# A change to a kernel

A Trainium2 kernel in Tile. Each change is traced through the code before it is run; then its result is given, and at the end why.

## The inputs

From the reference program:

~~~python
D_MODEL = 1024
BATCH = 1
SEQ = 2048
DEPTH = 1
DEC_BATCH = 8
DEC_SEQ = 4
PAST_LEN = 16384
PAGE_SIZE = 128
POOL_WIDTH = D_MODEL // 2
POOL_WINDOWS = (2, 4, 8, 16)
POOL_GROUPS = len(POOL_WINDOWS)
POOL_GROUP_DIM = POOL_WIDTH // POOL_GROUPS
POOL_HIST = max(POOL_WINDOWS) - 1
SSM_WIDTH = D_MODEL // 2
SSM_GROUP_DIM = 16
SSM_GROUPS = SSM_WIDTH // SSM_GROUP_DIM
SSM_STATE = 64
DT_MIN = 0.001
DT_MAX = 0.1
N_BRANCHES = 2
IN_WIDTH = POOL_WIDTH + SSM_WIDTH + N_BRANCHES * D_MODEL
D_FF = -(-8 * D_MODEL // (3 * 256)) * 256
RMS_EPS = 1e-6
kernel_name = 'hybrid_pool_s5_gated_decoder_step'
~~~

The reference program's inputs, by name, type and shape:

~~~text
x_prompt: float32 [1, 2048, 1024]
x_sample: float32 [8, 4, 1024]
state_pool: float32 [1, 8, 15, 512]
state_ssm_re: float32 [1, 8, 32, 64]
state_ssm_im: float32 [1, 8, 32, 64]
norm_mix: float32 [1, 1024]
w_in: float32 [1, 1024, 3072]
pool_w: float32 [1, 4, 128, 128]
pool_scale: float32 [1, 512]
ssm_a_re: float32 [1, 32, 64]
ssm_a_im: float32 [1, 32, 64]
ssm_log_dt: float32 [1, 32]
ssm_b_re: float32 [1, 32, 64, 16]
ssm_b_im: float32 [1, 32, 64, 16]
ssm_c_re: float32 [1, 32, 16, 64]
ssm_c_im: float32 [1, 32, 16, 64]
ssm_d: float32 [1, 512]
glu_w: float32 [1, 512, 512]
glu_b: float32 [1, 512]
w_branch_pool: float32 [1, 512, 1024]
w_branch_ssm: float32 [1, 512, 1024]
w_out: float32 [1, 1024, 1024]
norm_ffn: float32 [1, 1024]
ffn_w_gate: float32 [1, 1024, 2816]
ffn_w_up: float32 [1, 1024, 2816]
ffn_w_down: float32 [1, 2816, 1024]
norm_final: float32 [1024]
~~~

## The kernel

This version passes the check below. Parts that the changes do not touch are left out, as marked.

~~~python
from contextlib import ExitStack
from functools import partial
import concourse.bass as bass
import concourse.tile as tile
from concourse import mybir
from concourse._compat import with_exitstack
from concourse.masks import make_identity
F32 = mybir.dt.float32
F16 = mybir.dt.float16
BF16 = mybir.dt.bfloat16
I32 = mybir.dt.int32
AF = mybir.ActivationFunctionType
OP = mybir.AluOpType
# ... lines 14 to 20 left out
NT = NP_ + NS
D = 1024
KB = D // 128
# ... lines 24 to 27 left out
SUBC = [(i * 256, 256) for i in range(7)] + [(1792, 288)]
XR = [(0, 256), (256, 256), (512, 256), (768, 272)]
BLK = [(i * 128, 128) for i in range(16)] + [(2048, 32)]
class Env:
    pass
def pow2(E, b, n=1, tag="pw", lo=1e-30, hi=1e30):
# ... lines 34 to 40 left out
def split(E, hi, lo, x, s):
    E.nc.scalar.activation(hi, x, AF.Copy, scale=s)
    E.nc.vector.scalar_tensor_tensor(lo, x, s, hi, op0=OP.mult, op1=OP.subtract)
def rstd_of(E, ss, n, w=128):
# ... lines 45 to 51 left out
    for _ in range(3):
# ... lines 53 to 58 left out
        nc.vector.scalar_tensor_tensor(y, a, 1.5, y, op0=OP.add, op1=OP.mult)
    return y
def absmax(E, x, n=1, out=None):
    nc = E.nc
    m = E.small.tile([128, 2], F32, tag="am", name="am")
    nc.vector.tensor_reduce(m[:, 0:1], x, axis=AX.X, op=OP.max, apply_absolute_value=True)
    nc.gpsimd.partition_all_reduce(m[:, 1:2], m[:, 0:1], 128, RMAX)
    return m[:, 1:2]
def pow2_root(E, x, junk, ps, f):
# ... lines 68 to 78 stand in the diff
        nc.tensor.matmul(p[:, 256:257], E.ones, m[:1, 1:2], start=True, stop=True)
        top = p[:, 256:257]
    yield
    nc.vector.tensor_scalar(m[:, 2:3], top, 1e-36, 1e36, op0=OP.max, op1=OP.min)
    nc.vector.tensor_scalar(m[:, 3:4].bitcast(I32), m[:, 2:3].bitcast(I32), 1, None, op0=OP.logical_shift_right)
    nc.vector.tensor_scalar(m[:, 4:5].bitcast(I32), m[:, 3:4].bitcast(I32), 127 << 22, None, op0=OP.add)
    yield pow2(E, m[:, 4:5], 1, "pz")
def bcast_row(E, pool, t, n, name, bufs=None):
    r = pool.tile([128, n], F32, name=name, bufs=bufs)
    E.nc.sync.dma_start(r, bass.AP(tensor=t.tensor, offset=t.offset, ap=[[0, 128], [1, n]]))
    return r
def mm3(nc, q, ah, al, bh, bl, first, last):
    nc.tensor.matmul(q, ah, bh, start=first, stop=False)
    nc.tensor.matmul(q, ah, bl, start=False, stop=False)
    nc.tensor.matmul(q, al, bh, start=False, stop=last)
# ... lines 94 to 99 left out
def put_part(E, ps, eng, part, w, dst, n0, tag):
# ... lines 101 to 103 left out
    eng(dst[:, :, n0:n0 + w], p[:, :, :w])
class Win:
    def __init__(self, E, ctx, w_in, g):
        self.E, self.w = E, w_in
# ... lines 108 to 112 left out
        self.raw = ctx.enter_context(E.tc.tile_pool(name="wraw", bufs=2))
        self.wp = ctx.enter_context(E.tc.tile_pool(name="wpart", bufs=3))
        self.R, self.W = {}, {}
    def load(self, c, half=None):
        if c not in self.R:
            self.R[c] = self.raw.tile([128, KB, 256], F32, name="wr")
        n = slice(0, 256) if half is None else slice(half * 128, half * 128 + 128)
        w = self.w[:, c * 256:(c + 1) * 256].rearrange("(k p) f -> p k f", p=128)
        self.E.nc.sync.dma_start(self.R[c][:, :, n], w[:, :, n])
    def prep(self, c, ps=None, half=None):
        E, nc, t = self.E, self.E.nc, self.R[c]
        if c not in self.W:
            self.W[c] = [self.wp.tile([128, KB, 256], F16, name="w" + v) for v in "hl"] + [[None, None]]
# ... lines 126 to 134 stand in the diff
        nc.vector.tensor_scalar(cc[:, 0:1], inv, 1.0 / SX, None, op0=OP.mult)
        nc.vector.tensor_scalar(cc[:, 1:2], inv, 0.5 / SX, None, op0=OP.mult)
        for i in range(2):
            if half is None or half == i:
                cs[i] = cc
        for k in range(KB):
            if k % 4 == 0:
                yield
            split(E, wh[:, k, n], wl[:, k, n], t[:, k, n], gs[:, k:k + 1])
        yield
    def mm(self, ps, c, cb, xh, xl, n0, w):
        wh, wl, cc = self.W[c]
        q = ps.tile([128, 512], F32, name="mm", tag="mm", bufs=4)
        f, n = slice(cb * 128, cb * 128 + 128), slice(n0, n0 + w)
        for k in range(KB):
            mm3(self.E.nc, q[:, :w], wh[:, k, f], wl[:, k, f], xh[:, k, n], xl[:, k, n], k == 0, k == KB - 1)
        return q, cc[cb]
def norm_in(E, ps, win, x_p, x_s, xh, xl, u_d, s5):
    nc, tc = E.nc, E.tc
    with ExitStack() as ctx:
        ld = ctx.enter_context(tc.tile_pool(name="xld", bufs=5))
        wk = ctx.enter_context(tc.tile_pool(name="xwk", bufs=2))
        X = {}
# ... lines 158 to 166 left out
        win.load(2, 0)
        win.load(2, 1)
        load(1)
        load(2)
        win.load(3)
        load(3)
        def norm(bs):
            w = BLK[bs[0]][1]
            ss = E.small.tile([128, len(bs)], F32, tag=f"ss{len(bs)}", name="ss")
            for i, b in enumerate(bs):
# ... lines 177 to 183 left out
            for i, b in enumerate(bs):
                hi, lo = norm_parts(E, wk, X.pop(b), w, rs[:w, i:i + 1])
                n0 = BLK[b][0]
                T[b] = [partial(put_part, E, ps, nc.scalar.copy, hi, w, xh, n0, "tp"),
                        partial(put_part, E, ps, nc.vector.tensor_copy, lo, w, xl, n0, "s5")]
                yield
        nl = [4]
        T = {}
        def loads_to(b):
            while nl[0] <= min(b, 16):
                load(nl[0])
                nl[0] += 1
        def put(b):
            for f in T.pop(b):
                f()
# ... lines 199 to 210 stand in the diff
        step(w)
        step(g)
        step(w)
        step(g)
# ... lines 215 to 246 stand in the diff
                s5.loads()
            if p == 3:
                win.load(0)
            if p == 5:
                win.load(1)
            if p == 6:
                wp = win.prep(0)
            f = [f for b in nb for f in T.pop(b)] if p else []
# ... lines 255 to 281 stand in the diff
            q, cc = win.mm(ps, c, cb, xh, xl, n0, w)
            o = wk.tile([128, 512], F32, name="go", bufs=3)
            if c < 2:
                dst = u_d[512 + c * 256 + cb * 128:640 + c * 256 + cb * 128]
                nc.scalar.activation(o[:, :w], q[:, :w], AF.Copy, scale=cc[:, 0:1])
# ... lines 287 to 293 stand in the diff
HD = 16
SP = 64
NC = NP_ // L
UC = NC + 16
YC = NC + 8
def tt(E, o, a, b, op):
    E.nc.vector.tensor_tensor(o, a, b, op=op)
def exp_f32(E, pool, x, n, tag):
    nc = E.nc
# ... lines 303 to 317 left out
def sincos_f32(E, pool, x, n):
# ... lines 319 to 341 left out
    for i, (f, o) in enumerate(((s, c), (c, s))):
# ... lines 343 to 355 left out
class S5:
    def __init__(self, E, ctx, ps, w, u_d, y_d, outs):
        self.E, self.ctx, self.ps, self.w, self.u_d, self.y_d, self.outs = E, ctx, ps, w, u_d, y_d, outs
    def loads(self):
        E, nc, w = self.E, self.E.nc, self.w
        K = self.ctx.enter_context(E.tc.tile_pool(name="s5k", bufs=1, side="right", reuse_waits="tile"))
        self.K = K
        n = NG + NG // 2
        P = K.tile([128, 2, L + 1, n], F32, name="pw5")
# ... lines 365 to 367 left out
        BT = K.tile([128, 2, NG, HD], F32, name="bt")
        CT = K.tile([128, 2, NG, HD], F32, name="ct")
        self.dv = dv = K.tile([128, NG], F32, name="dv")
        PV = K.tile([128, 2, L, NG], F32, name="pv5")
# ... lines 372 to 381 left out
        for i, nm in enumerate(("ssm_a_re", "ssm_a_im")):
# ... lines 383 to 387 left out
        BA = s.tile([128, NG, HD], F32, name="ba")
        BB = s.tile([128, NG, HD], F32, name="bb")
# ... lines 390 to 392 left out
        for i, nm in enumerate(("ssm_c_re", "ssm_c_im")):
# ... lines 394 to 397 left out
        for i, nm in enumerate(("state_ssm_re", "state_ssm_im")):
# ... lines 399 to 401 left out
        nc.sync.dma_start(dv[112:128], w["ssm_d"].rearrange("o (g h) -> h (o g)", h=HD))
        self.L = ld, an, BA, BB, bn, cn, sn
    def bload(self, v):
        bn = self.l.tile([NG, 2, SP * HD], F32, name="bn")
        for i, nm in enumerate(("ssm_b_re", "ssm_b_im")):
            self.E.nc.sync.dma_start(bn[:, (i + v) % 2], self.w[nm].rearrange("o g p h -> (o g) (p h)"))
        return bn
    def btr(self, bn, dst):
        p = self.ps.tile([128, 512], F32, name="mm", tag="s5", bufs=2)
        src = bn.rearrange("g r (p h) -> g h (r p)", h=HD)
        for h in range(HD):
            self.E.nc.tensor.transpose(p[:, h * NG:(h + 1) * NG], src[:, h], self.E.id32[:NG, :NG])
        self.E.nc.vector.tensor_copy(dst.rearrange("p g h -> p h g"), p.rearrange("p (h g) -> p h g", g=NG))
    def setup(self):
        E, nc, w, ps = self.E, self.E.nc, self.w, self.ps
        n = NG + NG // 2
        P, EL, S0, S0P, BT, CT, PV = self.P, self.EL, self.S0, self.S0P, self.BT, self.CT, self.PV
        ld, an, BA, BB, bn, cn, sn = self.L
        with self.lx, E.tc.tile_pool(name="s5s", bufs=1, side="right", reuse_waits="tile") as s:
# ... lines 421 to 467 left out
            for j in range(L):
                nc.vector.tensor_copy(PV[:, :, j], P[:, :, L - 1 - j, :NG])
                if j % 4 == 3:
                    yield
            nc.vector.tensor_copy(EL[:, 0:2, 0], P[:, :, L, NG:])
# ... lines 473 to 485 left out
            tb = s.tile([128, NG, HD], F32, name="tb")
            crb = cr[:, :, None].to_broadcast([128, NG, HD])
            cib = ci[:, :, None].to_broadcast([128, NG, HD])
            for i, (x, y, op) in enumerate(((BA, BB, OP.add), (BB, BA, OP.subtract))):
# ... lines 490 to 509 left out
    def pools(self):
        E = self.E
        self.mats = self.ctx.enter_context(E.tc.tile_pool(name="s5m", bufs=1, side="right", reuse_waits="tile"))
        self.wk = self.ctx.enter_context(E.tc.tile_pool(name="s5w", bufs=1, side="right", reuse_waits="tile"))
        self.M = {}
    def outer(self, o, p, b):
        nc = self.E.nc
        t5 = self.mats.tile([128, 8, L, HD], F32, name="t5")
        for i, x in ((0, o), (1, t5)):
            nc.vector.tensor_tensor(x.rearrange("p g j h -> p j g h"), p[:, i][:, :, :, None].to_broadcast([128, L, 8, HD]),
                                    b[:, i][:, None].to_broadcast([128, L, 8, HD]), op=OP.mult)
        f = "p g j h -> p (g j h)"
        nc.vector.tensor_tensor(o.rearrange(f), o.rearrange(f), t5.rearrange(f), op=OP.add)
    def vmat(self, un):
        E, nc, ps, mp = self.E, self.E.nc, self.ps, self.mats
        G = slice(un * 8, un * 8 + 8)
        VT = mp.tile([128, 8, L, HD], F32, name="vt", tag="vt")
        self.outer(VT, self.PV[:, :, :, G], self.BT[:, :, G])
        yield 2 if un < 3 else 1
        V = mp.tile([128, 8, 128], F32, name="v5")
        for h in range(2):
            p = ps.tile([128, 512], F32, name="mm", tag="s5", bufs=2)
            for g in range(4):
                nc.tensor.transpose(p[:, g * 128:(g + 1) * 128], VT[:, h * 4 + g].rearrange("p j h -> p (j h)"), E.id32)
            nc.scalar.copy(V[:, h * 4:h * 4 + 4].rearrange("p g m -> p (g m)"), p)
        p = ps.tile([128, 512], F32, name="mm", tag="s5", bufs=2)
        for g in range(8):
            nc.tensor.matmul(p[:, g * HD:(g + 1) * HD], VT[:, g].rearrange("p j h -> p (j h)"),
                             self.CT[:, 0, un * 8 + g], start=True, stop=True)
        M = mp.tile([128, 8, HD], F32, name="m5")
        nc.scalar.copy(M.rearrange("p g h -> p (g h)"), p[:, :128])
        dd = mp.tile([128, 8, HD], F32, name="dd")
        hi = slice(96, 128)
# ... lines 543 to 558 stand in the diff
        self.outer(O, self.P[:, :, 1:, G], self.CT[:, :, G])
        self.M[un] = (T, O)
        yield 0
    def load(self, un):
        E, nc = self.E, self.E.nc
        U = self.wk.tile([128, 8, UC], F32, name="u5", bufs=2)
        self.U[un] = U
        o = self.u_d.offset + un * 128 * NT
        src = lambda c, n: bass.AP(tensor=self.u_d.tensor, offset=o + c, ap=[[NT, HD], [HD * NT, 8], [1, n]])
        nc.gpsimd.memset(U[64:128, :, NC:NC + 8], 0.0)
        nc.gpsimd.memset(U[0:64, :, NC + 8:], 0.0)
        for j in range(L):
            nc.sync.dma_start(U[HD * j:HD * j + HD, :, 0:NC], src(j * NC, NC))
            if j < 4:
                nc.sync.dma_start(U[HD * j:HD * j + HD, :, NC:NC + 8], src(NP_ + 8 * j, 8))
                nc.sync.dma_start(U[64 + HD * j:64 + HD * j + HD, :, NC + 8:], src(NP_ + 8 * j, 8))
    def states(self, un):
        E, nc, ps, wk = self.E, self.E.nc, self.ps, self.wk
        V, U = self.M[un][0], self.U[un]
        R = [wk.tile([128, 4, UC], F32, name=f"r{i}") for i in range(2)]
        for g in range(8):
            p = ps.tile([128, 512], F32, name="mm", tag="s5", bufs=2)
# ... lines 581 to 587 stand in the diff
        for r in range(4):
            er, ei, en = (self.EL[:, v, k, un * 4 + r:un * 4 + r + 1] for v in range(3))
            for i in range(2):
                nc.vector.scalar_tensor_tensor(o[i][:, r], x[i][:, r], er, a[i][:, r], op0=OP.mult, op1=OP.add)
            for i, e2 in ((0, en), (1, ei)):
                nc.vector.scalar_tensor_tensor(o[i][:, r], x[1 - i][:, r], e2, o[i][:, r], op0=OP.mult, op1=OP.add)
    def scan(self, un, R):
        E, nc, wk = self.E, self.E.nc, self.wk
        pr = slice(un * 4, un * 4 + 4)
# ... lines 597 to 599 left out
        for i, (x, y, op) in enumerate(((s0r, s0i, OP.subtract), (s0i, s0r, OP.add))):
# ... lines 601 to 603 left out
            tt(E, self.fin[:, i, 1:, pr], q[:, 2], R[i][:, :, NC + 8:].rearrange("p r b -> p b r"), OP.add)
        sl = lambda a, b, st: [R[i][:, :, a:b:st] for i in range(2)]
# ... lines 606 to 630 left out
    def outputs(self, un, a):
        E, nc, ps, wk = self.E, self.E.nc, self.ps, self.wk
        pr = slice(un * 4, un * 4 + 4)
        T, O = self.M.pop(un)
        U = self.U.pop(un)
        S = wk.tile([128, 8, YC], F32, name="st5")
        nc.gpsimd.memset(S[:, :, 0:1], 0.0)
        nc.scalar.copy(S[:, :, NC:], self.S0[:, un * 8:un * 8 + 8])
        for i in range(2):
# ... lines 640 to 646 stand in the diff
            nc.tensor.matmul(p[:, :YC], T[:, g].rearrange("p t h -> p (t h)"), U[:, g, :YC], start=True, stop=False)
            nc.tensor.matmul(p[:, :YC], O[:, g].rearrange("p t h -> p (t h)"), S[:, g], start=False, stop=True)
            nc.scalar.copy(Y[:, g], p[:, :YC])
            if g % 4 == 3:
                yield
        nc.vector.tensor_reduce(self.ymx[:, un:un + 1], Y.rearrange("p g c -> p (g c)"), axis=AX.X, op=OP.max,
                                apply_absolute_value=True)
        o = self.y_d.offset + un * 128 * NT
        dst = lambda c, n: bass.AP(tensor=self.y_d.tensor, offset=o + c, ap=[[NT, HD], [HD * NT, 8], [1, n]])
        for t in range(L):
            nc.sync.dma_start(dst(t * NC, NC), Y[HD * t:HD * t + HD, :, 0:NC])
            if t < 4:
                nc.sync.dma_start(dst(NP_ + 8 * t, 8), Y[HD * t:HD * t + HD, :, NC:])
        yield
    def finish(self):
        E, nc, ps, wk = self.E, self.E.nc, self.ps, self.wk
# ... lines 663 to 667 left out
        nc.scalar.copy(o[:, :256], p[:, :256])
        nc.scalar.copy(o[:16, 256:], p[:16, 256:])
# ... lines 670 to 676 left out
    def run(self):
# ... lines 678 to 680 left out
        for un in range(4):
            R = self.states(un)
# ... lines 683 to 687 left out
            yield from self.scan(un, R)
            yield from self.outputs(un, R)
# ... lines 690 to 694 left out
class FFN:
    P = {1: (0, 0), 2: (1, 1), 3: (6, 2), 4: (2, 3), 5: (3, 4), 6: (4, 5), 7: (5, 6)}
    def __init__(self, E, ctx, cf, f_d, fs, inv_hn, kf, wg, wu, wd):
        self.E, self.f_d, self.fs, self.inv_hn, self.kf = E, f_d, fs, inv_hn, kf
        self.wg, self.wu, self.wd = wg, wu, wd
        self.raw = ctx.enter_context(E.tc.tile_pool(name="fraw", bufs=1, side="right", reuse_waits="tile"))
# ... lines 701 to 703 left out
        self.R, self.W, self.C = {}, {}, {}
# ... lines 705 to 707 left out
    def load(self, i):
# ... lines 709 to 711 left out
        for nm, w in (("gr", self.wg), ("ur", self.wu)):
            r = self.raw.tile([128, KB, 128], F32, name=nm)
            nc.sync.dma_start(r, w[:, c].rearrange("(k p) f -> p k f", p=128))
            t.append(r)
        self.R[i] = t
# ... lines 717 to 720 left out
    def stat(self, i, d):
        E, nc = self.E, self.E.nc
        m = E.small.tile([128, 6], F32, tag="fm", name="fm")
        for j, t in enumerate((*(t.rearrange("p k f -> p (k f)") for t in self.R[i]), d)):
# ... lines 725 to 734 left out
        s, inv = pow2(E, b, 4, "pf", 2.0 ** -48, 1e18)
# ... lines 736 to 738 left out
        tt(E, c[:, 2:3], s[:, 0:1], inv[:, 1:2], OP.mult)
        nc.vector.tensor_scalar(c[:, 3:4], c[:, 2:3], -1.0, None, op0=OP.mult)
        nc.vector.tensor_scalar(c[:, 6:8], inv[:, 0:2], self.inv_hn, 4.0, op0=OP.mult, op1=OP.mult)
# ... lines 742 to 745 left out
        E, nc = self.E, self.E.nc
# ... lines 747 to 752 left out
    def prep(self, i):
        E, nc, c = self.E, self.E.nc, self.C[i]
        g, u = self.R.pop(i)
        f = "p k f -> p (k f)"
        a11, a12, a21, a22 = (t[:, k:k + 4].rearrange(f) for t in (g, u) for k in (0, 4))
        W = self.wp.tile([128, 2, 7, 512], F16, name="W")
        self.W[i] = W
        S = [self.cmb().rearrange("p (j n) -> p j n", j=2) for j in range(2)]
        s1, s2, s3, s4 = (t[:, j] for t in S for j in range(2))
        src = {0: (slice(0, 2), g.rearrange(f), c[:, 0:1]), 3: (slice(3, 5), S[0].rearrange(f), c[:, 1:2]),
               5: (slice(5, 7), S[1].rearrange(f), c[:, 1:2]), 2: (slice(2, 3), a22, c[:, 1:2])}
        def hi(k):
            o, x, s = src[k]
            nc.scalar.activation(W[:, 0, o].rearrange(f), x, AF.Copy, scale=s)
        def lo(k):
            o, x, s = src[k]
            o = [W[:, v, o].rearrange(f) for v in range(2)]
            nc.vector.scalar_tensor_tensor(o[1], x, s, o[0], op0=OP.mult, op1=OP.subtract)
        hi(0)
        tt(E, s1, a21, a22, OP.add)
        nc.vector.scalar_tensor_tensor(s2, a11, c[:, 3:4], s1, op0=OP.mult, op1=OP.add)
        yield
        hi(3)
        lo(0)
        yield
        nc.vector.scalar_tensor_tensor(s3, a11, c[:, 2:3], a21, op0=OP.mult, op1=OP.subtract)
        nc.vector.scalar_tensor_tensor(s4, a12, c[:, 2:3], s2, op0=OP.mult, op1=OP.subtract)
        hi(2)
        yield
        lo(2)
        hi(5)
        if i + 1 < NF:
            self.load(i + 1)
        yield
        lo(3)
        yield
        lo(5)
    def work(self, i):
        yield from self.prep(i + 1)
# ... lines 792 to 800 left out
    def tick(self):
        if self.bg is not None:
            next(self.bg, None)
    def part(self, i, r, first):
        E, nc, tmp = self.E, self.E.nc, self.tmp
# ... lines 806 to 809 left out
        bank = lambda: (self.px.tile([128, 512], F32, name="pa", bufs=2) if first else
                        self.ps.tile([128, 512], F32, name="p", bufs=6))[:, :w]
        def mm(q, p, begin, end):
            a, b = self.P[p]
            for k in range(4):
                ka = slice(k * 128, k * 128 + 128)
                for v, (x, y) in enumerate(((0, 0), (0, 1), (1, 0))):
                    nc.tensor.matmul(q, W[:, x, a, ka], X[b][:, y, k, :w], start=begin and k == v == 0,
                                     stop=end and k == 3 and v == 2, skip_group_check=True)
        def gate(g, nm):
            t = T(nm)
            nc.scalar.activation(t, g, AF.Tanh, scale=c[:, 4:5])
            nc.scalar.activation(t, t, AF.Identity, scale=c[:, 5:6], bias=c[:, 5:6])
# ... lines 823 to 833 left out
        nc.scalar.copy(p1, x)
        y = bank()
        mm(y, 5, True, False)
        nc.scalar.copy(p5, y)
        self.tick()
        mm(x, 6, False, False)
        nc.scalar.copy(u, x)
# ... lines 841 to 844 left out
        nc.scalar.copy(v, x)
# ... lines 846 to 857 left out
    def flush(self, i, g):
        s, j = divmod(i, 2 * NJ) if i < 2 * NJ else (1, i - 2 * NJ)
        self.E.nc.sync.dma_start(self.f_d[s][4 * g:4 * g + 4, :, j].rearrange("b p h n -> p b h n"), self.F[i % 2][g])
    def up(self, ctx, cf, X, F):
        E, nc = self.E, self.E.nc
# ... lines 863 to 866 left out
        for _ in self.prep(0):
            pass
        X[0] = []
        for j, src in enumerate(self.x_d):
            t = xp.tile([128, 2, 4, 256], F16, name=f"x0{j}")
            nc.sync.dma_start(t, src)
            X[0].append(t)
        self.tm2 = pool(cf, "ftm2", 2)
        self.ps = pool(cf, "fps", 2, space=PSUM)
        n = NF - 2
        with E.tc.manual_schedule(engines=IN_ORDER):
            for i in range(n):
                self.bg = self.work(i)
                for j, r in enumerate((1, 2, 3, 0)):
                    self.part(i, r, i == 0 and r in (1, 2))
                    if j == 2:
                        self.flush(i, 1)
                for _ in self.bg:
                    pass
                self.flush(i, 0)
        self.bg = None
        for j, (i, r) in enumerate(((n, 1), (n, 2), (n + 1, 2), (n + 1, 1), (n, 3), (n, 0), (n + 1, 3), (n + 1, 0))):
# ... lines 889 to 891 left out
            if j == 0:
                for _ in self.bg:
                    pass
                self.begin()
            if j > 3:
                self.flush(i, r // 2)
# ... lines 898 to 908 left out
        E, nc = self.E, self.E.nc
# ... lines 910 to 919 left out
    def wload(self, j):
        nc = self.E.nc
        t = []
        for c, nm in enumerate(("gr", "ur")):
# ... lines 924 to 926 left out
            t.append(r)
        self.R[j] = t
    def piece(self, j, w):
        return self.B[j][0] if w == 0 else self.B[j][(w + 1) // 2][:, (w + 1) % 2]
    def wprep(self, j):
        E, nc = self.E, self.E.nc
        (r0, r1), s = self.R.pop(j), self.sd[:, 0, 2 * j:2 * j + 1]
# ... lines 934 to 945 left out
        split(E, b[:, 0], b[:, 1], r0[:, 0], s)
        nc.gpsimd.tensor_tensor(Ta[:, 1], r0[:, 1], r0[:, 0], op=OP.subtract)
        nc.gpsimd.tensor_tensor(Tb[:, 1], r1[:, 1], r0[:, 1], op=OP.subtract)
# ... lines 949 to 960 left out
    def asplit(self, n):
        if n >= len(SEQ):
            return
        E, nc = self.E, self.E.nc
        k, A = SEQ[n][3], self.A.pop(n)
# ... lines 966 to 974 left out
        for x, o in ((A[:, :k, :, 0].rearrange("p a c n -> p c a n"), slice(0, 2)), (a22, 2), (S, slice(3, 7))):
            nc.scalar.copy(Q[:, 0, o][..., :k, :], x)
            tt(E, Q[:, 1, o][..., :k, :], x, Q[:, 0, o][..., :k, :], OP.subtract)
        self.aload(n + 3)
    def hload(self, s, b):
        if s < 2:
            self.H[s, b] = [self.xp.tile([128, 2, 512], F32, name=f"xq{3 + 2 * (b % 2) + i}") for i in range(2)]
            for i, h in enumerate(self.H[s, b]):
# ... lines 983 to 985 left out
    def down(self, ctx, gfin_d, yp, ys):
        E, nc = self.E, self.E.nc
        pool = lambda nm, b, **k: ctx.enter_context(E.tc.tile_pool(name=nm, bufs=b, reuse_waits="tile", **k))
        self.wx, wk = pool("wx", 5), pool("dwk", 1)
        self.ps = pool("dps", 8, space=PSUM)
        self.S = lambda: wk.tile([128, D], F32, name="S")
        self.yp, self.ys, self.wk = yp, ys, wk
# ... lines 993 to 995 left out
        for s in range(2):
            for b in range(8):
                nb = (s, b + 1) if b < 7 else (s + 1, 0)
                q = {p: self.ps.tile([128, 512], F32, name="pd") for p in self.ORDER}
                for g, (j, k) in enumerate(SETS[s]):
# ... lines 1001 to 1007 left out
                    if g == 0:
                        self.hload(*nb)
# ... lines 1010 to 1012 left out
                    Q = self.Q.pop(n - 1)
# ... lines 1014 to 1017 left out
                    for p in self.ORDER:
                        a, w = self.P[p]
                        for A, i, o in items:
                            W = self.piece(i, w)
# ... lines 1022 to 1028 left out
                if (s, b) == (0, 0):
                    f = self.fs.rearrange("p k h n -> p k (h n)")
                    nc.scalar.copy(fx[:, :, :NS], f)
# ... lines 1032 to 1035 left out
    def join(self, s, b, q):
        E, nc, K = self.E, self.E.nc, self.K[:, 1:2]
        h = self.H.pop((s, b))
# ... lines 1039 to 1044 left out
        nc.scalar.activation(p1, q[1], AF.Copy, scale=K)
# ... lines 1046 to 1048 left out
        nc.scalar.activation(p5, q[5], AF.Copy, scale=K)
# ... lines 1050 to 1067 left out
    def norm(self, h, b, w, order=(0, 1), halves=False):
        E, nc = self.E, self.E.nc
        ss = E.small.tile([128, 2], F32, tag="ss2", name="ss")
        for o in order:
# ... lines 1072 to 1083 left out
    def sample(self, s, fx):
        E, nc, K = self.E, self.E.nc, self.K[:, 1:2]
        q = self.ps.tile([128, KB, 2, NS], F32, name="pd")
        for e in range(KB):
# ... lines 1088 to 1090 left out
            for x, (W, k) in enumerate(items):
                first, end = x == 0, x == len(items) - 1
                for v in ((1, 0) if end else (0, 1)):
                    nc.tensor.matmul(q[:, e, 0] if v else q[:, e].rearrange("p v n -> p (v n)"), W[:, v, ec],
                                     fx[:, k, :NS] if v else fx[:, k], start=first and v == 0, stop=end and v == 0)
        t = self.wk.tile([128, KB, NS], F32, name=f"hs{s}")
        nc.scalar.activation(t, q[:, :, 0], AF.Copy, scale=K)
# ... lines 1098 to 1106 left out
        E, nc, t, h = self.E, self.E.nc, self.hs, self.hx
# ... lines 1108 to 1126 left out
class Pool:
    def __init__(self, E, ctx, ps, w, u_d, a_d, outs):
        self.E, self.ps, self.w, self.u_d, self.a_d, self.outs = E, ps, w, u_d, a_d, outs
        nc = E.nc
        self.K = K = ctx.enter_context(E.tc.tile_pool(name="plk", bufs=1, side="right", reuse_waits="tile"))
        self.wk = ctx.enter_context(E.tc.tile_pool(name="plw", bufs=1, side="right", reuse_waits="tile"))
# ... lines 1133 to 1139 left out
        for g, wd in enumerate(WIN):
# ... lines 1141 to 1143 left out
        self.last = K.tile([48, 512], F32, name="plast")
# ... lines 1145 to 1147 left out
    def load(self, g):
        up = self.wk.tile([128, NT], F32, name="up", bufs=2)
        self.E.nc.sync.dma_start(up, self.u_d[512 + g * 128:512 + (g + 1) * 128])
        self.UP[g] = up
    def mix(self, g):
        E, nc, wk = self.E, self.E.nc, self.wk
        up = self.UP.pop(g)
# ... lines 1155 to 1157 left out
        for lv in range(g + 1):
            sh = 1 << lv
            nx = wk.tile([128, L, NC], F32, name="lv", bufs=2)
            if sh < L:
                tt(E, nx[:, sh:], cur[:, sh:], cur[:, :L - sh], OP.add)
                tt(E, nx[:, :sh, 1:], cur[:, :sh, 1:], cur[:, L - sh:, :NC - 1], OP.add)
                nc.scalar.copy(nx[:, :sh, 0:1], cur[:, :sh, 0:1])
            else:
                tt(E, nx[:, :, 1:], cur[:, :, 1:], cur[:, :, :NC - 1], OP.add)
                nc.scalar.copy(nx[:, :, 0:1], cur[:, :, 0:1])
# ... lines 1168 to 1170 left out
        f1 = wk.tile([128, L, 2], F32, name="f1")
# ... lines 1172 to 1180 left out
        nc.scalar.copy(ex[:, :, :HIST], hp[:, :8 * HIST].rearrange("p (b k) -> p b k", k=HIST))
        nc.scalar.copy(ex[:, :, HIST:], us)
# ... lines 1183 to 1189 left out
        for i, (n0, w) in enumerate(SUB):
            q = self.ps.tile([128, 512], F32, name="mm", tag="s5", bufs=2)
            nc.tensor.matmul(q[:, :w], self.pw[:, g], df[:, n0:n0 + w], start=True, stop=True)
            a = wk.tile([128, 512], F32, name="ao", bufs=2)
            nc.scalar.activation(a[:, :w], q[:, :w], AF.Copy, scale=self.scl[:, g:g + 1])
            nc.vector.tensor_reduce(self.amx[:, g * 5 + i:g * 5 + i + 1], a[:, :w], axis=AX.X, op=OP.max,
                                    apply_absolute_value=True)
            nc.sync.dma_start(self.a_d[g * 128:(g + 1) * 128, n0:n0 + w], a[:, :w])
        yield
        cp = wk.tile([128, 48], F32, name="pc")
        nc.vector.tensor_copy(cp[:, :16].rearrange("p (c j) -> p j c", j=L), u3[:, :, NC - 2:])
# ... lines 1201 to 1203 left out
        nc.scalar.copy(self.last[:, g * 128:(g + 1) * 128], hp[:48, :128])
# ... lines 1205 to 1213 left out
    def finish(self):
        E, nc = self.E, self.E.nc
        op, os = self.outs
        nc.sync.dma_start(op[0, 0], self.last[1:16])
        for j in range(4):
            nc.sync.dma_start(os[0, :, HIST - 4 + j], self.last[16 + 8 * j:24 + 8 * j])
# ... lines 1220 to 1222 left out
class Branch:
    def __init__(self, E, ctx, w, y_d, a_d, g_d):
        self.E, self.w, self.y_d, self.a_d, self.g_d = E, w, y_d, a_d, g_d
        right = dict(side="right", reuse_waits="tile")
        self.wk = ctx.enter_context(E.tc.tile_pool(name="bwk", bufs=2, **right))
        self.wp = ctx.enter_context(E.tc.tile_pool(name="bw", bufs=1, **right))
    def weights(self, raw):
        E, nc, w = self.E, self.E.nc, self.w
        f = "p k f -> p (k f)"
        def part(nm, src):
# ... lines 1233 to 1235 left out
            s, inv = pow2(E, m)
# ... lines 1237 to 1240 left out
            nc.vector.tensor_copy(c[:, 0:1], inv)
# ... lines 1242 to 1249 left out
        for c in range(4):
            def src(r, c=c):
                for i, nm in enumerate(("w_branch_pool", "w_branch_ssm")):
                    nc.sync.dma_start(r[:, :, i * 256:(i + 1) * 256],
                                      w[nm][0, :, c * 256:(c + 1) * 256].rearrange("(k p) f -> p k f", p=128))
            self.wb.append(part(f"wb{c}", src))
            yield
    def scales(self):
        E, nc = self.E, self.E.nc
        K = E.const.tile([128, 12], F32, name="bk")
# ... lines 1260 to 1269 left out
        s, inv = pow2(E, b[:, 0:3], 3)
        nc.vector.tensor_copy(K[:, 0:2], s[:, 0:2])
        nc.vector.tensor_scalar(K[:, 2:3], s[:, 1:2], 0.25, None, op0=OP.mult)
        nc.vector.scalar_tensor_tensor(K[:, 3:4], inv[:, 0:1], 0.25, self.glu[2][:, 0:1], op0=OP.mult, op1=OP.mult)
        nc.vector.tensor_copy(K[:, 4:5], s[:, 2:3])
        nc.vector.tensor_copy(K[:, 5:6], inv[:, 2:3])
        t = E.small.tile([128, 1], F32, tag="bt1", name="bt1")
        nc.vector.scalar_tensor_tensor(t, inv[:, 1:2], 0.5, s[:, 2:3], op0=OP.mult, op1=OP.mult)
        for i in range(4):
            tt(E, K[:, 6 + i:7 + i], t, c[i][:, 0:1], OP.mult)
        E.inv_m = K[:, 5:6]
    def glu_tile(self, ps, n0, w, tag="mm", bufs=8):
        E, nc, wk, K = self.E, self.E.nc, self.wk, self.K
        n = slice(n0, n0 + w)
# ... lines 1284 to 1286 left out
        for i in range(2):
# ... lines 1288 to 1292 left out
            nc.scalar.activation(q1, q1, AF.Tanh, scale=0.7978845608028654)
# ... lines 1294 to 1307 left out
        gh, gl, _ = self.glu
        for e in range(4):
# ... lines 1310 to 1314 left out
            nc.scalar.activation(t[:, :w], p[:, :w], AF.Tanh, bias=self.gb[:, e:e + 1], scale=K[:, 3:4])
# ... lines 1316 to 1318 left out
    def merge_tile(self, ps, i, ah, al, bh, bl, nxt):
        E, nc, wk, K = self.E, self.E.nc, self.wk, self.K
        n0, w = SUBC[i]
        late = None
        def put(d, g):
            k = K[:, 6 + d // 2:7 + d // 2]
            split(E, self.M[i][0][:, d], self.M[i][1][:, d], g[:, 0, :256], k)
            if w > 256:
                split(E, self.Ms[0][:, d], self.Ms[1][:, d], g[:, 0, 256:], k)
        for d in range(8):
            g = wk.tile([128, 2, w], F32, name="g", tag="g", bufs=3)
            nc.sync.dma_start(g, bass.AP(tensor=self.g_d.tensor, offset=self.g_d.offset + d * 128 * NT + n0,
                                         ap=[[NT, 128], [D * NT, 2], [1, w]]))
            wh, wl, _ = self.wb[d // 2]
            for j, (xh, xl) in enumerate(((ah, al), (bh, bl))):
                c = slice(j * 256 + (d % 2) * 128, j * 256 + (d % 2) * 128 + 128)
                p = ps.tile([128, 512], F32, name="mm", tag="mm", bufs=8)
                for k in range(4):
                    mm3(nc, p[:, :w], wh[:, k, c], wl[:, k, c], xh[:, k], xl[:, k], k == 0, k == 3)
                nc.vector.scalar_tensor_tensor(g[:, j], g[:, j], 1.0, p[:, :w], op0=OP.add, op1=OP.mult)
            tt(E, g[:, 0], g[:, 0], g[:, 1], OP.add)
            if late:
                put(*late)
            late = (d, g)
            if d == 3 and nxt:
                next(nxt)
        put(*late)
class Out:
    def __init__(self, E, wp, w):
        self.E, self.wp, self.w = E, wp, w
    def weights(self, raw):
        E, nc = self.E, self.E.nc
# ... lines 1351 to 1353 left out
        for o in range(2):
            self.W.append([self.wp.tile([128, KB, 512], F16, name=f"wo{v}{o}") for v in "hl"])
        for c in range(4):
            t = raw.tile([128, KB, 256], F32, name="br")
            nc.sync.dma_start(t, self.w["w_out"][0, :, c * 256:(c + 1) * 256].rearrange("(k p) f -> p k f", p=128))
            s, inv = pow2(E, absmax(E, t.rearrange(f)))
            cc = slice((c % 2) * 256, (c % 2) * 256 + 256)
            split(E, *(v[:, :, cc] for v in self.W[c // 2]), t, s)
            nc.vector.tensor_copy(self.c[:, c:c + 1], inv)
            yield
    def run(self, ps, wk, x_p, x_s, gffn, sh, M, Ms, X, h_d, spare):
        E, nc = self.E, self.E.nc
        cm = E.const.tile([128, 4], F32, name="cm")
        nc.vector.tensor_scalar(cm, self.c, E.inv_m, None, op0=OP.mult)
        late = None
        for p in (*range(7), 8, 7):
            x = [wk.tile([128, D], F32, name="x", bufs=4) for i in range(2)]
            T = wk.tile([128, 3, 512], F32, name="T", bufs=1)
            if p < 8:
                w = 128
                for x1, b in zip(x, (p, p + 8)):
                    nc.sync.dma_start(x1, row_ap(x_p, b))
                    mh, ml = M[b // 2]
# ... lines 1377 to 1387 left out
            else:
# ... lines 1389 to 1397 left out
                for o in range(4):
                    oo = slice(o * 2 * NS, (o + 1) * 2 * NS)
                    nc.scalar.activation(t[:, oo], q[:, oo], AF.Copy, scale=cm[:, o:o + 1])
                for i, x1 in enumerate(x):
# ... lines 1402 to 1411 left out
            for i in range(2):
                ss = E.small.tile([128, 1], F32, tag="ss1", name="ss")
                nc.scalar.activation(T[:w, 0:2].rearrange("p a n -> p (a n)"), x[i][:w], AF.Square, accum_out=ss[:w])
                r.append(rstd_of(E, ss[:w], 1, w))
                if i == 0 and late:
                    self.put(ps, X, *late)
# ... lines 1418 to 1428 left out
        self.put(ps, X, *late)
    def put(self, ps, X, p, w, hi, lo):
        E, nc = self.E, self.E.nc
        xt, n0 = X(p)
        for i in range(7):
            q = ps.tile([128, 2, 4, 128], F16, name="tp", tag="tp", bufs=2)
            for v, part in enumerate((hi, lo)):
                for k in range(4):
                    nc.tensor.transpose(q[:, v, k, :w], part[:w, i, k * 128:(k + 1) * 128], E.id16[:w, :w])
            (nc.scalar.copy if i in (1, 2, 3, 5, 6) else nc.vector.tensor_copy)(xt[i][:, :, :, n0:n0 + w], q[:, :, :, :w])
# ... lines 1439 to 1445 left out
def trunk(ctx, tc, w, outs):
    E = Env()
    E.tc, E.nc = tc, tc.nc
    nc = E.nc
    enter = lambda c, **k: c.enter_context(tc.tile_pool(**k))
    E.const = enter(ctx, name="const", bufs=1)
    E.small = enter(ctx, name="small", bufs=4)
    dram = enter(ctx, name="dram", bufs=1, space=DRAM)
    u_d = dram.tile([1024, NT], F32, name="u_d")
    y_d = dram.tile([512, NT], F32, name="y_d")
    a_d = dram.tile([512, NT], F32, name="a_d")
    g_d = dram.tile([2 * D, NT], F32, name="g_d")
# ... lines 1458 to 1460 left out
    E.id16 = E.const.tile([128, 128], F16, name="id16")
    E.id32 = E.const.tile([128, 128], F32, name="id32")
    make_identity(nc, E.id16)
    make_identity(nc, E.id32)
    E.cnt = E.const.tile([128, 16], F32, name="cnt")
    nc.gpsimd.iota(E.cnt.rearrange("p (j c) -> p j c", c=2), pattern=[[1, 8], [8, 2]], base=1, channel_multiplier=0,
                   allow_small_or_imprecise_dtypes=True)
    E.ones = E.const.tile([1, 128], F32, name="ones")
# ... lines 1469 to 1474 left out
        setattr(E, nm, E.const.tile([128, 1], F32, name=nm))
# ... lines 1476 to 1478 left out
    with ExitStack() as cx:
        xp = enter(cx, name="xn", bufs=1)
        xh = xp.tile([128, KB, NT], F16, name="xh")
        xl = xp.tile([128, KB, NT], F16, name="xl")
        ps = enter(cx, name="psb", bufs=2, space=PSUM)
        win = Win(E, cx, w_in, w["norm_mix"])
        go = enter(cx, name="gout", bufs=2)
        with ExitStack() as cs:
            s5 = S5(E, cs, ps, w, u_d, y_d, [(outs[3], outs[6]), (outs[4], outs[7])])
            with E.tc.manual_schedule(engines=IN_ORDER):
                norm_in(E, ps, win, w["x_prompt"], w["x_sample"], xh, xl, u_d, s5)
            s5.pools()
# ... lines 1491 to 1506 stand in the diff
            with E.tc.manual_schedule(engines=IN_ORDER):
                for n in s5.run():
                    put(1 if n is None else n)
        with ExitStack() as cs:
            pool = Pool(E, cs, ps, w, u_d, a_d, (outs[2], outs[5]))
            for _ in pool.run():
                put(1)
        cb = ctx.enter_context(ExitStack())
        br = Branch(E, cb, w, y_d, a_d, g_d)
        for _ in br.weights(win.raw):
            put(1)
        br.scales()
        put(4)
        nxt = br.glu_tile(ps, *SUBC[0], "s5", 2)
        parts = next(nxt)
        put(5)
        next(nxt)
        put(100)
    fsp = enter(ctx, name="fsp", bufs=1, **left)
    fs = fsp.tile([128, NF, 2, 16], F32, name="fs")
    mp = enter(ctx, name="mx", bufs=16, **left)
    cf = ctx.enter_context(ExitStack())
    slot = lambda k, n: mp.tile([128, k, n], F16, name="m")
    order = (0, 4, 1, 5, 2, 6, 3, 7)
    with ExitStack() as cm:
        op = enter(cm, name="wo", bufs=1, **left)
        br.M = M = {}
        for i in order:
            M[i] = [slot(KB, 256) for v in "hl"]
        br.Ms = Ms = [op.tile([128, KB, NS], F16, name="ms" + v) for v in "hl"]
        out = Out(E, op, w)
        with cb:
            ps = enter(cb, name="psc", bufs=2, space=PSUM, reuse_waits="tile")
            wsteps = out.weights(enter(cb, name="braw", bufs=1, **right))
            for j, i in enumerate(order):
                cur, nxt = parts, None
                if j + 1 < len(order):
                    nxt = br.glu_tile(ps, *SUBC[order[j + 1]])
                    parts = next(nxt)
                br.merge_tile(ps, i, *cur, nxt)
                next(wsteps, None)
# ... lines 1548 to 1550 left out
        X = {}
# ... lines 1552 to 1567 left out
        with ExitStack() as co:
# ... lines 1569 to 1574 left out
            s, inv = pow2(E, gm[:, 1:2])
            nc.vector.tensor_copy(sc[:, 0:1], s)
            nc.vector.tensor_copy(sc[:, 1:2], inv)
            for i in (1, 0):
                ffn.load(i)
                for _ in ffn.stat(i, ffn.wdrow(i)):
                    pass
            ffn.pair(0)
            out.run(ps, wk, w["x_prompt"], w["x_sample"], gf, sc[:, 0:1], M, Ms, place, h_d,
                    lambda: ffn.raw.tile([128, D], F32, name="cmb", tag="cmb", bufs=2))
    ffn.xp, ffn.h_d = xp, h_d
    ffn.mx = mp
    F = [[mp.tile([128, 4, 2, 128], F32, name="m") for g in range(2)] for i in range(2)]
# ... lines 1588 to 1590 left out
def kernel(**inputs):
# ... lines 1592 to 1600 left out
    outs = [nc.dram_tensor(f"out_{i}_dram", s, mybir.dt.from_np(np.dtype(d)), kind="ExternalOutput").ap()
            for i, (s, d) in enumerate(_OUTS)]
# ... lines 1603 to 1606 left out
~~~

## The check

Each version is built for the chip and then run in the instruction-level simulator with its race detector on. The run must end, and the outputs must be finite and agree with the reference within bounds. A version can fail by a data race, a semaphore race, a deadlock, NaN or inf, wrong values, a read of memory that it has not written, or a refusal by the build. The simulator fills memory that was never written with NaN and refuses most reads of bytes that still belong to an earlier tile. Tile gives a tile its slot at its first write; tiles of one tag take their slots in the order in which the code first writes them, while other ready work may be reordered; a deadlock over slots is found when the kernel is built.

## Change 1, to the kernel above

~~~diff
--- before.py
+++ after.py
@@ -68,11 +68,13 @@
     nc = E.nc
     m = E.small.tile([128, 6], F32, tag="pr", name="pr")
     nc.scalar.activation(junk, x, AF.Square, accum_out=m[:, 0:1])
-    nc.vector.tensor_tensor(m[:, 0:1], m[:, 0:1], f, op=OP.mult)
     if ps is None:
+        yield
+        nc.vector.tensor_tensor(m[:, 0:1], m[:, 0:1], f, op=OP.mult)
         nc.gpsimd.partition_all_reduce(m[:, 1:2], m[:, 0:1], 128, RMAX)
         top = m[:, 1:2]
     else:
+        nc.vector.tensor_tensor(m[:, 0:1], m[:, 0:1], f, op=OP.mult)
         p = ps.tile([128, 512], F32, name="mm", tag="s5", bufs=2)
         nc.tensor.transpose(p[:1, :128], m[:, 0:1], E.id32)
         nc.vector.tensor_reduce(m[:1, 1:2], p[:1, :128], axis=AX.X, op=OP.max)
@@ -126,9 +128,11 @@
         n = slice(0, 256) if half is None else slice(half * 128, half * 128 + 128)
         wh, wl, cs = self.W[c]
         root = pow2_root(E, t[:, :, n], wh[:, :, n].bitcast(BF16), ps, self.g2[:, 1:2])
-        next(root)
-        yield
-        s, inv = next(root)
+        r = next(root)
+        while r is None:
+            yield
+            r = next(root)
+        s, inv = r
         gs = E.small.tile([128, KB], F32, tag="gs", name="gs")
         nc.vector.tensor_scalar(gs, self.g, s, None, op0=OP.mult)
         cc = E.small.tile([128, 2], F32, tag="wc", name="wc", bufs=6)
@@ -199,12 +203,19 @@
         def step(g, n=1):
             for _ in range(n):
                 next(g, None)
+        last = []
+        def flush():
+            while last:
+                last.pop()()
         def cols(n0, w, c, cb):
             q, cc = win.mm(ps, c, cb, xh, xl, n0, w)
-            o = wk.tile([128, 288], F32, name="uo", bufs=3)
-            nc.scalar.activation(o[:, :w], q[:, :w], AF.Copy, scale=cc[:, 0:1])
             r0 = (c - 2) * 256 + cb * 128
-            nc.scalar.dma_start(u_d[r0:r0 + 128, n0:n0 + w], o[:, :w])
+            def out():
+                o = wk.tile([128, 288], F32, name="uo", bufs=3)
+                nc.scalar.activation(o[:, :w], q[:, :w], AF.Copy, scale=cc[:, 0:1])
+                flush()
+                last.append(lambda: nc.scalar.dma_start(u_d[r0:r0 + 128, n0:n0 + w], o[:, :w]))
+            return out
         setup = s5.setup()
         g, w = norm([0]), win.prep(2, ps, 0)
         step(g)
@@ -215,32 +226,35 @@
         step(w)
         put(0)
         step(w)
+        o = [cols(0, 128, 2, 0)]
         g, w = norm([1]), win.prep(2, ps, 1)
         step(g)
         step(w)
         step(g)
         step(w)
+        o.pop()()
         step(g)
-        cols(0, 128, 2, 0)
         step(w, 2)
         loads_to(5)
         put(1)
+        o = [cols(0, 128, 2, 1), cols(128, 128, 2, 0), cols(128, 128, 2, 1)]
         g, w = norm([2, 3]), win.prep(3, ps)
         step(g)
+        o[0]()
         step(w)
         step(g)
-        cols(0, 128, 2, 1)
+        o[1]()
         step(w)
-        step(g, 2)
-        cols(128, 128, 2, 0)
+        step(g)
+        o[2]()
+        step(g)
+        put(2)
         step(w, 2)
-        put(2)
-        cols(128, 128, 2, 1)
         put(3)
         w = None
         for p in range(8):
             bs = [2 * p + 4, 2 * p + 5] if p < 6 else [16] if p == 6 else []
-            nb = [b for b in (2 * p + 2, 2 * p + 3) if p and b < 16] + ([16] if p == 7 else [])
+            nb = [b for b in (2 * p + 2, 2 * p + 3) if p and b < 16]
             g = norm(bs) if bs else iter(())
             loads_to(2 * p + 9)
             if p == 0:
@@ -255,27 +269,28 @@
             cc = ((2, 0), (2, 1), (3, 0), (3, 1))
             n0, w = (p * 256, 256)
             if p == 7:
-                for x in f:
-                    x()
                 w = 288
             step(g)
             for j, (c, cb) in enumerate(cc):
                 if p == 0 and j < 2:
                     step(g)
                     continue
-                cols(n0, w, c, cb)
-                if p < 7:
-                    for x in (f[:1], f[1:3], f[3:], ())[j]:
-                        x()
+                o = cols(n0, w, c, cb)
+                for x in (f[:1], f[1:3], f[3:], ())[j]:
+                    x()
+                if p == 6 and j == 2:
+                    put(16)
+                o()
                 step(g)
                 if p == 6:
                     step(wp)
                 if p > 0:
                     step(setup)
             step(g, 4)
+        flush()
         for _ in setup:
             pass
-def chunk(E, ps, wk, win, c, xh, xl, u_d, g_d):
+def chunk(E, ps, wk, win, c, xh, xl, u_d, g_d, last):
     nc = E.nc
     for cb in range(2):
         for n0, w in SUB:
@@ -287,7 +302,9 @@
             else:
                 dst = g_d[(c - 4) * 256 + cb * 128:(c - 4) * 256 + cb * 128 + 128]
                 nc.scalar.activation(o[:, :w], q[:, :w], AF.Tanh, scale=cc[:, 1:2])
-            nc.sync.dma_start(dst[:, n0:n0 + w], o[:, :w])
+            while last:
+                last.pop()()
+            last.append(partial(nc.scalar.dma_start, dst[:, n0:n0 + w], o[:, :w]))
             yield
 L = 8
 NG = 32
@@ -543,16 +560,17 @@
         tt(E, dd[hi], self.dv[hi, G][:, :, None].to_broadcast([32, 8, HD]),
            E.id32[hi, None, 112:128].to_broadcast([32, 8, HD]), OP.mult)
         tt(E, M[hi], M[hi], dd[hi], OP.add)
-        self.M[un] = (V, M)
+        E, nc = self.E, self.E.nc
+        TT = mp.tile([128, L, 8, HD], F32, name="tt5", tag="vt")
+        nc.gpsimd.memset(TT, 0.0)
+        for t in range(L):
+            nc.sync.dma_start(TT[0:HD * (t + 1), t], M[HD * (L - 1 - t):128])
+        self.M[un] = (V, TT)
         yield 0
     def tmat(self, un):
         E, nc, mp = self.E, self.E.nc, self.mats
         G = slice(un * 8, un * 8 + 8)
-        V, M = self.M[un]
-        TT = mp.tile([128, L, 8, HD], F32, name="tt5", tag="vt")
-        nc.gpsimd.memset(TT, 0.0)
-        for t in range(L):
-            nc.sync.dma_start(TT[0:HD * (t + 1), t], M[HD * (L - 1 - t):128])
+        V, TT = self.M[un]
         T = mp.tile([128, 8, L, HD], F32, name="t")
         nc.scalar.copy(T.rearrange("p g t h -> p t g h"), TT)
         O = mp.tile([128, 8, L, HD], F32, name="o5")
@@ -581,7 +599,7 @@
             nc.tensor.matmul(p[:, :UC], V[:, g], U[:, g], start=True, stop=True)
             e = (g % 2) * 64
             for i in range(2):
-                nc.scalar.copy(R[i][e:e + 64, g // 2], p[i * 64:i * 64 + 64, :UC])
+                (nc.vector.tensor_copy if i else nc.scalar.copy)(R[i][e:e + 64, g // 2], p[i * 64:i * 64 + 64, :UC])
         return R
     def cmul_add(self, un, k, o, x, a):
         nc = self.E.nc
@@ -640,7 +658,7 @@
             nc.vector.tensor_copy(self.fin[:, i, 0, pr], a[i][:, :, NC - 1])
             for e in range(2):
                 nc.vector.tensor_copy(S[i * 64:i * 64 + 64, e::2, 1:NC], a[i][e * 64:e * 64 + 64, :, 0:NC - 1])
-        yield (3, 2, 2, 2)[un]
+        yield (3, 2, 2, 4)[un]
         Y = wk.tile([128, 8, YC], F32, name="y5")
         for g in range(8):
             p = ps.tile([128, 512], F32, name="mm", tag="s5", bufs=2)
@@ -1491,16 +1509,18 @@
             def chunks():
                 order = (0, 1, *range(4, 12))
                 win.load(order[2])
-                first = win.prep(order[1])
+                first, last = win.prep(order[1]), []
                 for i, c in enumerate(order):
                     wp = win.prep(order[i + 2]) if i + 2 < len(order) else iter(())
-                    for k, _ in enumerate(chunk(E, ps, go, win, c, xh, xl, u_d, g_d)):
-                        if i == 0 and k < 4:
+                    for k, _ in enumerate(chunk(E, ps, go, win, c, xh, xl, u_d, g_d, last)):
+                        if i == 0 and k < 5:
                             next(first)
-                        if k in (4, 6, 8, 9):
+                        if k in (1, 3, 7, 8, 9) if i else k > 4:
                             next(wp, None)
                         if k == 5 and i + 3 < len(order):
                             win.load(order[i + 3])
+                        if i == len(order) - 1 and k == 9:
+                            last.pop()()
                         yield
             work = chunks()
             put = lambda n: [next(work, None) for _ in range(n)]
~~~

### Trace

**Step 1. Hunks.**
- `pow2_root`: with `ps is None` it gains a `yield` before the multiply; buffers are `small` tag `pr` and the junk in `wh`.
- `Win.prep`: yields once for every `None` from `root`.
- `norm_in`, `cols`: returns a closure; the copy to `uo` (bufs 3) is deferred, and its DMA is deferred once more through `last`.
- `norm_in`, first blocks: `cols` calls move ahead of the preps; PSUM tag `mm`, bufs 4.
- `norm_in`, loop: block 16 is put at `p == 6, j == 2`; copies follow the puts.
- `chunk`: the DMA is deferred and moves to the scalar queue.
- `vmat`/`tmat`: the `tt5` tile (tag `vt`), its memset and its DMAs move into `vmat`.
- `states`: half of the PSUM copies go to VectorE.
- `outputs`: the yield value for un = 3 becomes 4.
- `chunks`: step indices change for `first` and `wp`, and a last flush is added.

**Step 2. How many steps does `prep` now need?**
With `ps` given, `root` gives one `None` (the common `yield` after `top`), then the pair from `yield pow2(...)`. Step 1 ends at that `None`. Step 2 computes `gs` and `cc` and stops at `k == 0`. Step 3 splits k = 0..3 and stops at `k == 4`. Step 4 splits k = 4..7 and stops at the last `yield`. Four steps, as before.

With `ps is None`, `root` gives `None` after the activation, then `None` at the common `yield`, then the pair. Step 1: first `None`. Step 2: second `None`. Step 3: `gs`, `cc`, stop at k = 0. Step 4: splits k = 0..3, stop at k = 4. Step 5: splits k = 4..7. Five steps are now needed.

**Step 3. Do the callers give the count?**
`prep(2, ps, 0)`: two steps stand in the unchanged run after the `cols` hunk (`step(w)`, `step(g)`, `step(w)`, `step(g)`), then one before and one after `put(0)`, four in all. The new `o = [cols(0, 128, 2, 0)]` follows the fourth, so `wh[:, 0:8, 0:128]` and `cs[0]` are complete. `prep(2, ps, 1)`: 1 + 1 + 2 = 4, before `cols(0, 128, 2, 1)`. `prep(3, ps)`: 1 + 1 + 2 = 4. Those counts agree.

`first = win.prep(order[1])`, ps None: `k < 5` gives k = 0..4, five steps. `wp` at i = 0: `k > 4` gives k = 5..9, five. At i > 0: (1, 3, 7, 8, 9), five. These callers were raised from four to five.

That leaves `wp = win.prep(0)` in `norm_in`, also with ps None. It is created at p = 6. Its only advance is
`if p == 6: step(wp)`
inside `for j, (c, cb) in enumerate(cc)`, with four entries in `cc` and n = 1. So j = 0 reaches the first `None`, j = 1 the second, j = 2 computes `gs` and `cc`, and j = 3 splits k = 0..3. At p = 7 the condition is false. All of this loop is printed or in the diff, from `s5.loads()` to `for _ in setup`.

**Step 4. Can a fifth step come from elsewhere?**
`wp` is a local of `norm_in`; the function returns nothing and does not store it. `chunks` makes its own generators: `first` for `order[1]` = 1, and `wp` for `order[2]` = 4 onward. Chunk 0 has none there. So k = 4..7 of `self.W[0]` never pass through `split`.

**Step 5. What is in those bytes when they are read?**
The `wh` tile of chunk 0 was covered by the Square junk, `wh[:, :, n].bitcast(BF16)`, so `wh[:, 4:8]` holds squares in bf16 bits read as fp16. The `wl` tile is written only by `split`, on `wl[:, k, n]`, so `wl[:, 4:8]` has no writer. Pool `wpart` has bufs = 3 and tags from the names `wh` and `wl`; first writes go in the order c = 2, 3, 0, so chunk 0 gets the third slot of each, not one that chunk 2 or 3 filled.

`chunk(..., 0, ...)` calls `win.mm`, whose loop `for k in range(KB)` runs to 7. At k = 4, `mm3` does `nc.tensor.matmul(q, ah, bl, ...)`, then `nc.tensor.matmul(q, al, bh, ...)` with `al = wl[:, 4, f]`. That stationary operand is unwritten memory. The simulator's fill makes it NaN. The read happens on every schedule.

**Step 6. Held PSUM tiles.**
The first `mm` tile is copied by `o.pop()()` before the next three are made; those three are copied by `o[0]`, `o[1]`, `o[2]` in order. At most three are held in four slots, and the next `cols` at p = 0, j = 2 comes after all the copies. No cycle here.

**Step 7. Block 16.**
At p = 6, `norm([16])` has had one step before the loop and one after each of j = 0 and j = 1, three by `put(16)`. Three steps also sufficed for `norm([0])` before `put(0)`; the yields between are left out, but with a single block the count is equal. At p = 7, `nb` holds 16 and 17, both barred by `b < 16`, so `f` is empty and T[16] is popped once.

**Step 8. Deferred DMAs.**
Each closure in `cols` binds its own `o`, `r0`, `n0` and `w`. `flush()` runs before each append and again after the loop, so one `uo` tile waits among three. In `chunk`, `partial` fixes the operands; the remaining entry is popped at the last chunk's k = 9. The last store of chunk 1 is traced one put later than before; whether Pool's load always comes after it depends on yields partly left out. ScalarE may issue a plain copy: the Trainium skill's DMA page gives ACT as an HWDGE issuer.

**Step 9. `tt5` and `states`.**
`tt5` shares tag `vt` with `VT`. In `vmat` all reads of `VT` (transposes, then the matmuls with `CT`) precede the memset, so the slot can free. The order of `vmat(un + 1)` against `tmat(un)` is in the unprinted lines of `run`; no verdict is drawn. The new VectorE copy reads fp32 PSUM rows 64..127 and writes SBUF, one input, legal by the PSUM page's access table.

**Step 10. Weighing.**
The certain fault is the missing fifth step of `prep(0)`: chunk 0's matmuls at k = 4 read `wl[:, 4]`, which nothing wrote. It is met before anything doubtful in Pool. The forecast is a read of unwritten memory.

Verdict before the run: it reads memory that it has not written, or goes out of bounds (chance of passing: 4 in 100).

### Result

The version read memory that it had not written, or went out of bounds.

~~~text
RuntimeError: Attempt to read data for sbuf tensor wl_1789 (id: 189) accessed memory that's uninitialized
~~~

## Trying a fix

Step 5 found it: `wl_1789` is, very likely, chunk 0's `wl`, unwritten at `wl[:, 4:8]` for want of the fifth step counted in step 3. One more advance of `wp` is owed. `p == 7` supplies it evenly; the other printed `prep` callers already give full counts.

~~~diff
--- before.py
+++ after.py
@@ -283,5 +283,5 @@
                 o()
                 step(g)
-                if p == 6:
+                if p > 5:
                     step(wp)
                 if p > 0:
~~~

At `p == 7, j == 0` the fifth step splits k = 4..7 of chunk 0, before `chunks` reads it; the later three steps find at most an exhausted generator, since `step` uses `next(g, None)`. No tile or slot is added. The remaining risk is a fault the first hid, in the deferred stores or the moved `tt5`. The build got through, and `outputs` alone gives 23 puts, past the deferred chunk 1 store, so passing is likely. Chance of passing: 90 in 100.

The patched version passed the check.

The run confirms the missing fifth advance; the patched version was not run on a chip. The patch cures the fault: it splits k = 4..7 of chunk 0 before `chunk` reads them, and gives up no part of the change. The count of 23 puts agrees with the printed yields of `outputs`. No run tested the deferred stores or the moved `tt5` alone. No other printed caller of `prep` needs mending.

## Why change 1 failed

The deciding rule is the check's: memory that nothing has written may not be read. Before the change `prep` took four advances on either path, and the four `step(wp)` calls at `p == 6` ran the last splits of chunk 0 as well.

A chip would be harmed (not run): by the code, `wh[:, 4:8]` would still hold the Square junk and `wl[:, 4:8]` stale bytes, so chunk 0's products would be wrong.

The trace in hindsight. The forecast was right. Steps 2 to 4 decided it, and step 5 followed the lack to its operand.

Step 8 left open chunk 1's last store against Pool's load, and step 9 the order of `vmat` and `tmat`. The patched version keeps both arrangements and passes, which settles them for the simulator only. For the store the printed yields suffice, given the five pieces of `SUB` that `g * 5 + i` implies (its own line is left out): it is issued in the 21st advance of `chunks`, and `outputs` alone gives 23. The trace named no second fault, and the run shows none.

To carry over. When a generator gains a yield on one branch, count the advances at every caller that takes that branch, including callers the change leaves alone, and check that the last writing segment runs before its tile is read.
